# A change to a kernel

A Trainium2 kernel in raw Bass. Each change is traced through the code before it is run; then its result is given, and at the end why.

## The inputs

From the reference program:

~~~python
D_MODEL = 1024
BATCH = 1
SEQ = 1024
DEPTH = 2
GRID_W = 64
Q_BLOCK = 128
HEAD_DIM = 64
EPS = 1e-6
ROPE_THETA = 10000.0
A_HEADS = 8
A_KV_HEADS = 2
A_GROUPS = A_HEADS // A_KV_HEADS
A_Q = A_HEADS * HEAD_DIM
A_KV = A_KV_HEADS * HEAD_DIM
A_OUT = A_Q
B_HEADS = 8
B_NOPE = 64
B_ROPE = 32
B_V = 64
B_Q_LORA = 256
B_KV_LORA = 128
B_OUT = B_HEADS * B_V
C_HEADS = 16
C_KV_HEADS = 4
C_GROUPS = C_HEADS // C_KV_HEADS
C_Q = C_HEADS * HEAD_DIM
C_KV = C_KV_HEADS * HEAD_DIM
WINDOW = 128
EVEN_IN = A_Q + 2 * A_KV + A_OUT + B_Q_LORA + B_KV_LORA + B_ROPE + B_OUT
EVEN_MIX = A_OUT + B_OUT
ODD_IN = C_Q + 2 * C_KV + C_Q
ODD_MIX = C_Q
N_EVEN = (DEPTH + 1) // 2
N_ODD = DEPTH // 2
DEPTH_2 = 1
CHUNK = 64
D_MIX = D_MODEL
D_LRU = D_MIX // 2
LRU_BLOCKS = 8
LRU_BLOCK = D_LRU // LRU_BLOCKS
CONV_WIDTH = 4
LRU_C = 8.0
GLA_HEADS = 4
GLA_DV = (D_MIX - D_LRU) // GLA_HEADS
GLA_DK = GLA_DV // 2
GLA_K = GLA_HEADS * GLA_DK
GLA_V = GLA_HEADS * GLA_DV
GATE_RANK = 16
GATE_TAU = 16.0
def setup_inputs(seed=0):
    out = dict(first_inputs(seed))
    for name, value in second_inputs(seed + 1).items():
        if name != "x":
            out[name + "_2"] = value
    return out
def setup_inputs(seed=0):
    import zlib
    import numpy as np
    out = dict(_drawn_inputs(seed))
    spreads = {}
    factors = {'norm_w': 8.0,
     'a_q_norm': 8.0,
     'a_k_norm': 8.0,
     'b_q_lora_norm': 8.0,
     'b_kv_lora_norm': 8.0,
     'c_sink': 8.0,
     'norm1_2': 2.899,
     'lru_ba_2': 36.326,
     'lru_bi_2': 32.542,
     'gla_b_alpha_2': 8.0,
     'gla_norm_2': 6.818,
     'norm2_2': 4.29,
     'final_norm_2': 7.767,
     'conv_b_2': 3.217}
    for name, (base, spread) in spreads.items():
        noise = np.random.default_rng([zlib.crc32(name.encode()), seed]).standard_normal(out[name].shape)
        drawn = base * np.exp(spread * noise) if base else spread * noise
        out[name] = __import__('jax').numpy.asarray(drawn.astype(out[name].dtype))
    for name, factor in factors.items():
        out[name] = (out[name] * factor).astype(out[name].dtype)
    return out
~~~

## The kernel

This version passes the check below. Parts that the changes do not touch are left out, as marked.

~~~python
from contextlib import ExitStack
import numpy as np
import concourse.bass as bass
from concourse import mybir
F32 = mybir.dt.float32
F32R = mybir.dt.float32r
ALU = mybir.AluOpType
ACT = mybir.ActivationFunctionType
AX_X = mybir.AxisListType.X
P = 128
SEQ = 1024
DM = 1024
TT = SEQ // P
DT = DM // P
HALF = 512
HD = 64
# ... lines 17 to 22 left out
C_HEADS, C_KV = 16, 4
# ... lines 24 to 29 left out
WIN = 3 * P
# ... lines 31 to 33 left out
def shape_constants():
# ... lines 35 to 47 left out
    at = angles(tok, B_ROPE)
    ang_b = np.tile(np.concatenate([at, at]), (4, 1))
    rel = np.arange(WIN)[None, :] - P - np.arange(P)[:, None]
# ... lines 51 to 56 left out
    at, where = 0, {}
# ... lines 58 to 60 left out
    return np.ascontiguousarray(np.concatenate([v.astype(f) for v in parts.values()], 1)), where
class Signal:
    def __init__(self, sem, known):
        self.sem, self.known, self.n, self.values = sem, known, 0, {}
    def up(self, *key, by=1):
        self.n += by
        self.values[key] = self.n
        return self.sem, by
    def landed(self, *key):
        return self.up(*key, by=16)
    def at(self, *key):
        return self.sem, (1 if self.known is None else self.known[key])
    def all_so_far(self):
        return self.sem, self.n
    def steps(self, *names):
        return [Step(self, name) for name in names]
# ... lines 77 to 79 left out
    def up(self, *key):
        return self.chain.up(self.name, *key)
    def at(self, *key):
        return self.chain.at(self.name, *key)
def rows(i, n=P):
    return slice(i * n, (i + 1) * n)
def halves(h):
    return slice(h * HALF, (h + 1) * HALF)
def build(nc, d, where, known):
# ... lines 89 to 91 left out
    def signal(name):
        signals[name] = Signal(ctx.enter_context(nc.semaphore(name)), known[name] if known else None)
        return signals[name]
    BASE = 16512
    def place(name, kb, shape, dt=F32):
        return nc.alloc_sbuf_tensor_at(name, shape, dt, offset=BASE + int(kb * 1024))
# ... lines 98 to 100 left out
    ps = ctx.enter_context(nc.psum_tensor("ps", [P, 8, HALF], F32))
# ... lines 102 to 125 left out
    MIX = place("MIX", 79.5, [P, DT, SEQ])
# ... lines 127 to 132 left out
    class Stage:
        def __init__(self, x, squares, high, low):
            self.x, self.sq, self.high, self.low = x, squares, high, low
# ... lines 136 to 145 left out
    def cols(w, c0, m=P):
        v = w.rearrange("(k p) n -> p k n", p=P)
        return lambda dst: [(dst, v[:, :, c0:c0 + m])]
# ... lines 149 to 153 left out
    def own_places(name, *kbs):
        return tuple(place(f"{name}{i}", kb, [P, DT, P], F32 if i == 0 else F32R)[:, :, :] for i, kb in enumerate(kbs))
# ... lines 156 to 166 left out
    def act_high(t):
        raw, high, _ = places(t)
# ... lines 169 to 174 left out
        act.activation(high[:, :, :], raw[:, :, :], ACT.Copy).then_inc(*w_high.up(t))
    def pool_low(t):
        raw, high, low = places(t)
        pool.wait_ge(*w_high.at(t))
        pool.tensor_tensor(low[:, :, :], raw[:, :, :], high[:, :, :].bitcast(F32), ALU.subtract).then_inc(*w_low.up(t))
    def pe_feature(t, k, high, low):
# ... lines 181 to 187 left out
        terms = ((both, high), (both, low)) if w.stacked else ((wh, high), (wh, low), (wl, high))
# ... lines 189 to 194 left out
    def pe_tile(t, high, low, made=None, beside=None):
        for k in range(tiles[t].kt):
            if made:
                pe.wait_ge(*made(k))
            pe_feature(t, k, high, low)
            if beside:
                beside(k)
    def pe_two_tiles(first, second, high, low, made):
        for k in range(DT - 2):
            pe.wait_ge(*made(k))
            pe_feature(first, k, high, low)
            pe_feature(second, k, high, low)
        for t in (first, second):
            for k in range(DT - 2, DT):
                pe.wait_ge(*made(k))
                pe_feature(t, k, high, low)
    def act_evict(t, dst, func=ACT.Copy, scale=1.0):
# ... lines 212 to 219 left out
    EVEN_GATES = [tile(cols(even_in, c0 + i * P)) for i in range(4) for c0 in (E_GA, E_GB)]
# ... lines 221 to 232 left out
    B_PARTS = [("n", 0), ("k", 0), ("r", 0), ("r", 1), ("n", 1), ("k", 1), ("n", 2), ("k", 2), ("n", 3), ("k", 3)]
# ... lines 234 to 248 left out
    S_GATES = [tile(cols(second_in, c0 + i * P)) for c0 in (S_LG, S_G) for i in range(4)]
# ... lines 250 to 295 left out
    def dve_spread(n, rc, at=FIRST, spot=None):
# ... lines 297 to 301 left out
    def pe_spread(n, at=FIRST, spot=None, bank=6):
# ... lines 303 to 309 left out
    def dve_normalize(n, gain, shift, turned=None, at=FIRST):
        dve.wait_ge(*spread_turned.at(turned or n))
        for f in range(DT + 1):
# ... lines 313 to 317 left out
            if f:
                p = f - 1
                dve.wait_ge(*n_high.at(n, p))
                dve.scalar_tensor_tensor(at.low[:, p, :], T1[:, p % 2, :], shift[:, p:p + 1] if shift is not None else 0.0,
                                         at.high[:, p, :].bitcast(F32), ALU.add, ALU.subtract).then_inc(*n_low.up(n, p))
    def act_normalize(n, shift, beside={}, at=FIRST):
        for f in range(DT):
# ... lines 325 to 327 left out
            act.activation(at.high[:, f, :], T1[:, f % 2, :], ACT.Identity,
                           bias=shift[:, f:f + 1] if shift is not None else 0.0).then_inc(*n_high.up(n, f))
    m_high, m_low = signal("m_high"), signal("m_low")
    def act_split_mix(n, mix):
        for f in range(DT):
            act.activation(HH[:, f, :], mix(f), ACT.Copy).then_inc(*m_high.up(n, f))
    def dve_split_mix(n, mix):
        for f in range(DT):
            dve.wait_ge(*m_high.at(n, f))
            dve.tensor_tensor(HL[:, f, :], mix(f), HH[:, f, :].bitcast(F32), ALU.subtract).then_inc(*m_low.up(n, f))
# ... lines 338 to 469 left out
    def act_start():
# ... lines 471 to 479 left out
        for f in range(DT):
            act.wait_ge(*x_turned.at(f))
            act.activation(X[:, f, :], pair(2 * (f % 2)), ACT.Copy).then_inc(*x_copied.up(f))
# ... lines 483 to 541 left out
    def act_modulate():
        act.wait_ge(*mod_made.at(0, "gain"))
        for f in range(DT):
            if f % 2 == 0:
# ... lines 546 to 548 left out
                act.activation(T1[:, 0, :], XN[:, f, :], ACT.Identity, bias=MOD[:, f:f + 1],
# ... lines 550 to 553 left out
            act.activation(HH[:, f, :], T1[:, f % 2, :], ACT.Copy).then_inc(*n_high.up(0, f))
# ... lines 555 to 563 left out
    CQH, CQL = place("CQH", 35, [P, 2, SEQ], F32R), place("CQL", 15, [P, 2, SEQ], F32R)
    CKH, CKL = place("CKH", 23, [P, 1, SEQ], F32R), place("CKL", 27, [P, 1, SEQ], F32R)
    KRR = place("KRR", 31, [P, SEQ])
    tables_in = signal("tables_in")
    rope_mm, rope_turned = signal("rope_pe").steps("mm", "turned")
    rope_swapped = [signal("rope_swapped0"), signal("rope_swapped1")]
    rope_copied, rope_sr = signal("rope_act").steps("copied", "sr")
    rope_ms, rope_rc, rope_spread, rope_parts, rope_added, rope_done = signal("rope_dve").steps(
        "ms", "rc", "spread", "parts", "added", "done")
    va_turned, va_copied, krs_high, krs_low = signal("va_turned"), signal("va_copied"), signal("krs_high"), signal("krs_low")
    lat_summed, lat_turned = signal("lat_pe").steps("summed", "turned")
    lat_copied, lat_sr, lat_high = signal("lat_act").steps("copied", "sr", "high")
    lat_ms, lat_rc, lat_spread, lat_scaled, lat_low = signal("lat_dve").steps("ms", "rc", "spread", "scaled", "low")
# ... lines 577 to 616 left out
    def act_rope_copy(t, r, gain, rows_=slice(0, P), square=True, G=None):
        g = (G if G is not None else RG0)[rows_, (r + 1) % 2, :]
        act.wait_ge(*w_used.at(t))
        if not square:
            act.activation(g, pair(2 * (t % 2), rows_), ACT.Copy, scale=gain).then_inc(*ev_act.up(t))
            return
        act.activation(g, pair(2 * (t % 2), rows_), ACT.Copy, scale=gain).then_inc(*rope_copied.up(r))
# ... lines 624 to 698 left out
    def act_latent(c):
        t = EVEN_LAT[c]
        act.wait_ge(*w_used.at(t))
        act.activation(LAT[:, c, :], pair(2 * (t % 2)), ACT.Copy).then_inc(*lat_copied.up(c))
# ... lines 703 to 707 left out
    def act_latent_highs():
        for j, hi in enumerate((CQH[:, 0, :], CQH[:, 1, :], CKH[:, 0, :])):
            act.wait_ge(*lat_scaled.at(j))
            act.activation(hi, LAT[:, j, :], ACT.Copy).then_inc(*lat_high.up(j))
    def act_even_proj():
# ... lines 713 to 715 left out
        for j, t in enumerate(EVEN_PROJ):
# ... lines 717 to 726 left out
            elif j == 12:
                act.activation(KRS[0:32, :], KRR[0:32, :], ACT.Copy).then_inc(*krs_high.up(0))
                act.activation(KRS[32:64, :], KRR[0:32, :], ACT.Copy).then_inc(*krs_high.up(1))
# ... lines 730 to 742 left out
            elif j == 4:
                act.wait_ge(*w_used.at(t))
                act.activation(RWD[0:B_ROPE, :], pair(2 * (t % 2), slice(B_ROPE, 2 * B_ROPE)), ACT.Copy).then_inc(
# ... lines 746 to 773 left out
    def dve_latents():
        for j, (hi, lo, gain) in enumerate(((CQH[:, 0, :], CQL[:, 0, :], col["q_lora"][:, 0:1]),
# ... lines 776 to 781 left out
        for j, (hi, lo) in enumerate(((CQH[:, 0, :], CQL[:, 0, :]), (CQH[:, 1, :], CQL[:, 1, :]), (CKH[:, 0, :], CKL[:, 0, :]))):
            dve.wait_ge(*lat_high.at(j))
            dve.tensor_tensor(lo, LAT[:, j, :], hi.bitcast(F32), ALU.subtract).then_inc(*lat_low.up(j))
# ... lines 785 to 824 left out
    gated, ri_moved = signal("gated"), signal("ri_moved")
# ... lines 826 to 829 left out
    mixed, ri_wide, v_high, v_low, pool_gated, pool_q_high, *pool_lows = pool_made.steps(
        "mixed", "ri_wide", "v_high", "v_low", "gated", "q_high", "q_low", "k_low", "r_low")
    first_lows = signal("first_low").steps("q_low", "k_low", "r_low")
# ... lines 833 to 837 left out
    def two(name, first, second, shape):
        return [place(f"{name}{i}", kb, shape, F32R) for i, kb in enumerate((first, second))]
# ... lines 840 to 853 left out
    A.mix = lambda h: h // 2
# ... lines 855 to 857 left out
    A.values = lambda h: VA[:, :, rows(h // 4, HD)]
# ... lines 859 to 873 left out
    B.mix = lambda h: 4 + h // 2
# ... lines 875 to 877 left out
    B.values = lambda h: VB[:, :, rows(h, HD)]
# ... lines 879 to 881 left out
    def act_query(D, h, piece):
        g, base = D.tag, (h % 2) * HD
        if piece < 2:
            if h >= 2 and piece == 0:
                act.wait_ge(*s_done.at(g, 8 * (h - 2) + 7))
            act.activation(D.QD1[h % 2][rows(piece, HD), :], D.q(h), ACT.Copy).then_inc(*q_high.up(g, h, piece))
        elif piece == 2:
            act.activation(D.KS[h % 2][base:base + HD, :], KN[base:base + HD, h // 2, :], ACT.Copy).then_inc(*k_high.up(g, h))
        else:
            src, at = QR[rows(h % 4, 32), h // 4, :], rope_parts_of(h)[piece - 3]
            act.activation(D.QRS[h % 2][at:at + 32, :], src, ACT.Copy).then_inc(*r_high.up(g, h, piece - 3))
# ... lines 893 to 897 left out
    def rest_query(eng, D, h, piece):
        g, base = D.tag, (h % 2) * HD
        q_low, k_low, r_low = lows(h)
        if piece < 2:
            eng.wait_ge(*(pool_q_high if D.queries_by_pool and h else q_high).at(g, h, 1))
            eng.tensor_tensor(D.QD2[h % 2][rows(piece, HD), :], D.q(h), D.QD1[h % 2][base:base + HD, :].bitcast(F32),
                              ALU.subtract).then_inc(*q_low.up(g, h, piece))
        elif piece == 2:
            eng.wait_ge(*k_high.at(g, h))
            eng.tensor_tensor(D.KS[h % 2][HD - base:2 * HD - base, :], KN[base:base + HD, h // 2, :],
                              D.KS[h % 2][base:base + HD, :].bitcast(F32), ALU.subtract).then_inc(*k_low.up(g, h))
# ... lines 909 to 914 left out
    def pool_values(D, h):
# ... lines 916 to 920 left out
        pool.tensor_copy(v[:, :, 0:HD], D.values(h)).then_inc(*v_high.up(g, h))
        pool.wait_ge(*v_high.at(g, h))
        pool.tensor_tensor(v[:, :, HD:P], D.values(h), v[:, :, 0:HD].bitcast(F32), ALU.subtract).then_inc(*v_low.up(g, h))
    def pe_dense(D, banks_free):
        g = D.tag
        for s in range(N + 4):
# ... lines 927 to 953 left out
            if s >= 4:
# ... lines 955 to 962 left out
                for k in range(4 * (s % 2), 4 * (s % 2) + 4):
                    for n, pt in enumerate((D.PTH, D.PTL)):
                        last = pe.matmul(ps[:, 6 + pg % 2, 0:2 * P], D.VS[D.v_of(h)][:, k, :], pt[pg % 2][:, k, :],
# ... lines 966 to 971 left out
    def dve_dense(D):
        g = D.tag
        for s in range(N + 6):
# ... lines 975 to 994 left out
            if s >= 7 and s % 2 == 1:
# ... lines 996 to 998 left out
                if not D.gate_by_pool:
                    mix = MIX[o, D.mix(h), rows(pg % 4, 2 * P)]
                    dve.wait_ge(*pv_done.at(g, pg))
                    dve.tensor_tensor(mix, ps[0:HD, 6 + pg % 2, 2 * P:4 * P], mix, ALU.mult).then_inc(*gated.up(g, pg))
                dve.wait_ge(*ot_done.at(g, pg))
                if pg >= 2:
                    dve.wait_ge(*mixed.at(g, pg - 2))
                dve.tensor_tensor(D.O2[o, pg % 2, :], ps[0:HD, 6 + pg % 2, 0:2 * P], D.OT[o, pg % 2, :],
                                  ALU.add).then_inc(*o2_done.up(g, pg))
    def act_dense(D, beside=None):
        g = D.tag
        for s in range(N + 6):
            c = slice(s % 4, s % 4 + 1)
            if 2 <= s < N + 2:
# ... lines 1013 to 1015 left out
                for j in range(2):
                    act.wait_ge(*t_done.at(g, p, j))
                    act.activation(D.PTH[p // 2 % 2][:, 4 * j:4 * j + 4, rows(p % 2)],
                                   ps[:, 4 + j, :].rearrange("p (k n) -> p k n", k=4), ACT.Copy).then_inc(*h_out.up(g, p, j))
            if s < N:
# ... lines 1021 to 1023 left out
                act.activation(D.PR[:, s % 3, :], pair(2 * (s % 2)), ACT.Exp, bias=NM[:, c],
                               accum_out=RS[:, c]).then_inc(*e_done.up(g, s))
            if s >= 6 and s % 2 == 0:
                pg = (s - 5) // 2
                act.wait_ge(*pv_done.at(g, pg))
                if D.gate_by_pool:
                    if pg:
                        act.wait_ge(*pool_gated.at(g, pg - 1))
                    act.activation(D.RIS[rows(pg // 4 % 2, HD), :], ps[0:HD, 6 + pg % 2, 2 * P:4 * P],
                                   ACT.Copy).then_inc(*ri_moved.up(g, pg))
                if pg >= 2:
                    act.wait_ge(*o2_done.at(g, pg - 2))
                act.activation(D.OT[rows(pg // 4 % 2, HD), pg % 2, :], ps[HD:P, 6 + pg % 2, 0:2 * P],
                               ACT.Copy).then_inc(*ot_done.up(g, pg))
# ... lines 1038 to 1044 left out
    def pool_dense(D, beside=None):
        g = D.tag
        pool_values(D, 0)
        for s in range(N + 6):
# ... lines 1049 to 1056 left out
            if s >= 7 and s % 2 == 1:
# ... lines 1058 to 1060 left out
                mix = MIX[o, D.mix(h), rows(pg % 4, 2 * P)]
                if D.gate_by_pool:
                    pool.wait_ge(*ri_moved.at(g, pg))
                    pool_in_turn()
                    pool.tensor_tensor(mix, D.RIS[o, :], mix, ALU.mult).then_inc(*pool_gated.up(g, pg))
                else:
                    pool.wait_ge(*gated.at(g, pg))
                pool.wait_ge(*o2_done.at(g, pg))
                pool_in_turn()
                pool.tensor_tensor(mix, D.O2[o, pg % 2, :], mix, ALU.mult).then_inc(*mixed.up(g, pg))
# ... lines 1071 to 1087 left out
    def act_a_key(g):
# ... lines 1089 to 1091 left out
        act.activation(A.KS[g][rows(g, HD), :], QKA[rows(g, HD), 4, :], ACT.Copy).then_inc(*k_high.up("A", g))
# ... lines 1093 to 1096 left out
    def act_attention_a():
        def beside(s):
            if s in (16, 18):
                act_high(B_PROJ[(s - 16) // 2])
            elif s == 20:
                act.wait_ge(*uv_in.at())
                act.activation(UVH[:, :], UV[:, :], ACT.Copy).then_inc(*uv_high.up())
# ... lines 1104 to 1146 left out
    def pe_b_proj():
        pe.wait_ge(*e_done.at("A", N - 1))
        pe.wait_ge(*uv_low.at())
        for i, t in enumerate(B_PROJ):
            high, low = (CKH, CKL) if B_PARTS[i][0] == "k" else (CQH, CQL)
            pe_tile(t, high, low)
# ... lines 1153 to 1155 left out
    def act_b_proj():
        for i, t in enumerate(B_PROJ):
# ... lines 1158 to 1172 left out
            if VB_AFTER <= i < VB_AFTER + 4:
                for v in range(2 * (i - VB_AFTER), 2 * (i - VB_AFTER) + 2):
                    act.wait_ge(*vb_done.at(v))
                    act.activation(VB[:, v, :], ps[:, 4 + v % 2, :], ACT.Copy).then_inc(*vb_copied.up(v))
            if i == 8:
                act.wait_ge(*rope_added.at("B0"))
                act.wait_ge(*mixed.at("A", N // 2 - 1))
# ... lines 1180 to 1217 left out
    def sp_even_out():
        sp.wait_ge(*rope_added.at("B1"))
        sp_weights(EVEN_OUT[0])
        sp.wait_ge(*mixed.at("B", N // 2 - 1))
# ... lines 1222 to 1235 left out
    def act_even_out():
        act.wait_ge(*mixed.at("B", N // 2 - 1))
# ... lines 1238 to 1244 left out
    def dve_even_out():
        dve.wait_ge(*mixed.at("B", N // 2 - 1))
# ... lines 1247 to 1258 left out
    QC, KC = place("QC", 3, [P, DT, SEQ]), place("KC", 35, [P, 2, SEQ])
    VC, VFC = place("VC", 43, [P, TT, C_KV * HD]), place("VFC", 51, [P, 2, SEQ])
    vc_turned, vc_copied = signal("vc_turned"), signal("vc_copied")
# ... lines 1262 to 1266 left out
    def mix_pair(i, n):
        return GATE67[:, 0:26:25, rows(n)] if i == C_KV - 1 else MIX[:, 2 * i:2 * i + 2, rows(n)]
    def sp_odd_proj():
        for t in ODD_PROJ[:3]:
            sp_weights(t)
        sp.wait_ge(*ev_dve.at(EVEN_OUT[-1]))
        sp.dma_start(d["spill"], X[:, :, :]).then_inc(*x_spilled.landed(1))
        for i, t in enumerate(ODD_PROJ[3:]):
            sp_weights(t)
            if i == 0:
                sp.dma_start(AWAY[:, :], const("away")).then_inc(*c_tables.landed(0))
                sp.dma_start(SLOPE[:, :], const("slopes")).then_inc(*c_tables.landed(1))
                sp.dma_start(SINK[:, :], d["c_sink"][0:1, :].to_broadcast([P, C_HEADS])).then_inc(*c_tables.landed(2))
    def pe_odd_proj():
        pe_two_tiles(ODD_PROJ[0], ODD_PROJ[1], HH, HL, lambda k: n_low.at(1, k))
        for i, t in enumerate(ODD_PROJ):
            if i >= 2:
                pe_tile(t, HH, HL)
            if 4 <= i < 6:
                f = i - 4
                pe.wait_ge(*ev_act.at(ODD_KV[2 + f]))
                for t in range(TT):
                    last = pe.transpose(pair(4 + 2 * f)[:, rows(t)], VFC[:, f, rows(t)], IDENT[:, :])
                last.then_inc(*vc_turned.up(f))
    def act_odd_proj():
        act_two_tiles(ODD_PROJ[0])
        act_normalize(1, MOD[:, 24:32])
        act.activation(SP8[:, 0, :], col["lambda"], ACT.Abs).then_inc(*soft.up("abs"))
        act.wait_ge(*soft.at("abs"))
        act.activation(SP8[:, 1, :], SP8[:, 0, :], ACT.Exp, scale=-1.0).then_inc(*soft.up("exp"))
        def evict(i, t):
            if i < 4:
                act_evict(t, (KC, VFC)[i // 2][:, i % 2, :])
            elif i < 12:
                if i == 4:
                    act.wait_ge(*x_spilled.at(1))
# ... lines 1303 to 1309 stand in the diff
                    act.wait_ge(*w_used.at(t))
                act_evict(t, mix_of(i - 12), ACT.Silu)
        act_high(ODD_PROJ[2])
        evict(0, ODD_PROJ[0])
        evict(1, ODD_PROJ[1])
        for i, t in enumerate(ODD_PROJ):
            if i >= 2:
                if i + 1 < len(ODD_PROJ):
                    act_high(t + 1)
                evict(i, t)
    def pool_odd_proj():
        for i, t in enumerate(ODD_PROJ):
            pool_low(t)
            if 12 <= i < 16:
                pool.wait_ge(*w_low.at(t))
                if i == 12:
                    pool.wait_ge(*c_tables.at(2))
                    pool.wait_ge(*n_low.at(1, DT - 1))
                pool_c_bias(0, i - 12)
                pool.wait_ge(*c_bias.at(0, i - 12))
    def dve_odd_proj():
        dve_normalize(1, GS[:, 1, :], MOD[:, 24:32])
        lam, terms = col["lambda"], 9
        dve.wait_ge(*soft.at("exp"))
        dve.tensor_scalar(SP8[:, 2, :], SP8[:, 1, :], 2.0, None, ALU.add).then_inc(*soft.up("two"))
        dve.wait_ge(*soft.at("two"))
        dve.reciprocal(SP8[:, 3, :], SP8[:, 2, :]).then_inc(*soft.up("over"))
        dve.wait_ge(*soft.at("over"))
        dve.tensor_tensor(SP8[:, 4, :], SP8[:, 1, :], SP8[:, 3, :], ALU.mult).then_inc(*soft.up("z"))
        dve.wait_ge(*soft.at("z"))
        dve.tensor_tensor(SP8[:, 5, :], SP8[:, 4, :], SP8[:, 4, :], ALU.mult).then_inc(*soft.up("zz"))
        dve.memset(SP8[:, 6, :], 1.0 / (2 * terms + 1)).then_inc(*soft.up("sum", terms))
        dve.wait_ge(*soft.at("zz"))
        for k in range(terms - 1, -1, -1):
            dve.wait_ge(*soft.at("sum", k + 1))
            dve.tensor_tensor(SP8[:, 6, :], SP8[:, 6, :], SP8[:, 5, :], ALU.mult).then_inc(*soft.up("times", k))
            dve.wait_ge(*soft.at("times", k))
            dve.tensor_scalar(SP8[:, 6, :], SP8[:, 6, :], 1.0 / (2 * k + 1), None, ALU.add).then_inc(*soft.up("sum", k))
        dve.wait_ge(*soft.at("sum", 0))
        dve.tensor_tensor(SP8[:, 6, :], SP8[:, 6, :], SP8[:, 4, :], ALU.mult).then_inc(*soft.up("atanh"))
        dve.tensor_scalar(SP8[:, 7, :], lam, -1.0, 0.0, ALU.mult, ALU.max).then_inc(*soft.up("max"))
        dve.wait_ge(*soft.at("max"))
        dve.scalar_tensor_tensor(SP8[:, 7, :], SP8[:, 6, :], 2.0, SP8[:, 7, :], ALU.mult, ALU.add).then_inc(*soft.up("plus"))
        dve.wait_ge(*soft.at("plus"))
        for j, f in enumerate((-LRU_C, -2 * LRU_C, LRU_C)):
            dve.tensor_scalar(NSP[:, j, :], SP8[:, 7, :], f, None, ALU.mult).then_inc(*soft.up("scaled", j))
        for f in range(2):
            dve.wait_ge(*vc_turned.at(f))
            dve.tensor_copy(VC[:, :, rows(f)], pair(4 + 2 * f).rearrange("p (t n) -> p t n", t=TT)).then_inc(*vc_copied.up(f))
        dve.wait_ge(*c_tables.at(2))
        dve.tensor_scalar(NSINK[:, :], SINK[:, :], -1.0, None, ALU.mult).then_inc(*c_sinks.up())
        for r in range(2):
            dve.wait_ge(*c_key_high.at(0, r))
            dve.tensor_tensor(C_KL[0][rows(r, HD), :], KC[0:HD, 0, :], C_KH[0:HD, 0, :].bitcast(F32),
                              ALU.subtract).then_inc(*c_key_low0.up(0, r))
        for t in range(2):
            dve.wait_ge(*c_query_high.at(t))
            dve.tensor_tensor(C_QL[:, t, :], QC[:, t, :], C_QH[t][:, :].bitcast(F32), ALU.subtract).then_inc(
                *c_query_low0.up(t))
    NG = C_KV * TT
    NU = 2 * NG
# ... lines 1371 to 1392 stand in the diff
    def key_low_of(i):
        return (c_key_low if i else c_key_low0).at(i, 1)
    def query_low_of(t):
        return (c_query_low if t >= 2 else c_query_low0).at(t)
    def c_pool_in_turn():
        pool.wait_ge(*c_pool.all_so_far())
    def pe_c_scores(u):
        g, p = u // 2, u % 2
        i, n = g // TT, g % TT
        lo, hi, _ = window(n)
        w, t, keys = (hi - lo) * P, 2 * i + p, slice(lo * P, hi * P)
        if n == 0:
            if p == 0:
                pe.wait_ge(*key_low_of(i))
            pe.wait_ge(*query_low_of(t))
        high, low = C_QH[t % 4], C_QL[:, t, :]
        for m, (q, k) in enumerate(((high, C_KH[:, i, :]), (low, C_KH[:, i, :]), (high, C_KL[i]))):
            for j in range(2):
                if u and m == 0:
                    pe.wait_ge(*c_biased.at(u - 1, j))
                r = rows(j, HD)
                last = pe.matmul(ps[:, j, 0:w], q[r, rows(n)], k[r, keys], start=(m == 0), stop=(m == 2))
                if m == 2:
                    last.then_inc(*c_scored.up(u, j))
    def pe_c_turn(u):
        p = u % 2
        lo, hi, _ = window(u // 2 % TT)
        nk = hi - lo
        pe.wait_ge(*c_raised.at(u, 1))
        if u >= 2:
            pe.wait_ge(*c_low.at(u - 2))
        for j in range(2):
            for k in range(nk):
                last = pe.transpose(ps[:, 2 + 2 * p + j, rows(k)], C_PR[:, 2 * p + j, rows(3 - nk + k)], IDENT[:, :])
        last.then_inc(*c_turned.up(u))
# ... lines 1428 to 1434 stand in the diff
    def pe_c_values(g):
        i, n = g // TT, g % TT
        lo, hi, _ = window(n)
        pe.wait_ge(*c_low.at(2 * g + 1))
# ... lines 1439 to 1449 stand in the diff
        pe.wait_ge(*ev_act.at(ODD_PROJ[-2]))
        for u in range(NU + 4):
            if u < NU:
                pe_c_scores(u)
            if u == 1:
                pe.wait_ge(*ev_act.at(ODD_PROJ[-1]))
            if 1 <= u <= NU:
                pe_c_turn(u - 1)
            if u % 2 == 1 and 3 <= u < NU + 3:
                pe_c_spread((u - 3) // 2)
            if u % 2 == 0 and 4 <= u:
                pe_c_values((u - 4) // 2)
    def dve_c_bias(u, j):
        g, hd = u // 2, 2 * (u % 2) + j
        i, n = g // TT, g % TT
        lo, hi, b0 = window(n)
        w = (hi - lo) * P
        dve.wait_ge(*c_scored.at(u, j))
        if u >= 2:
            dve.wait_ge(*c_raised.at(u - 2, j))
        if n == 0:
            dve.wait_ge(*c_bias.at(i, hd))
        dve.tensor_tensor_reduce(C_SB[:, hd, WIN - w:WIN], ps[:, j, 0:w], BF[i % 2][:, hd, b0:b0 + w], -1.0,
                                 NSINK[:, 4 * i + hd:4 * i + hd + 1], ALU.add, ALU.min,
                                 C_NM[:, g % 2, hd:hd + 1]).then_inc(*c_biased.up(u, j))
# ... lines 1475 to 1481 stand in the diff
        high, _ = of_pair(u, C_PTH)
        dve.wait_ge(*c_high.at(u))
        dve.tensor_tensor(low, turned, high.bitcast(F32), ALU.subtract).then_inc(*c_low.up(u))
    def dve_c_inverse(g):
        dve.wait_ge(*c_raised.at(2 * g + 1, 1))
# ... lines 1487 to 1509 stand in the diff
            if u % 2 == 0 and 2 <= u <= NU:
                dve_c_inverse((u - 2) // 2)
            if u < NU:
                dve_c_bias(u, 0)
# ... lines 1514 to 1532 stand in the diff
        if i:
            act.wait_ge(*c_raised.at(16 * i - 1, 1))
        act.activation(C_SB[:, :, WIN:WIN + 1], NSINK[:, 4 * i:4 * i + 4].unsqueeze(2), ACT.Copy).then_inc(*c_sink.up(i))
    def act_c_raise(u, j):
        g, hd = u // 2, 2 * (u % 2) + j
        lo, hi, _ = window(g % TT)
        c0 = WIN - (hi - lo) * P
        act.wait_ge(*c_biased.at(u, j))
        if u >= 2:
            act.wait_ge(*c_turned.at(u - 2))
        act.activation(C_PR[:, hd, c0:WIN + 1], C_SB[:, hd, c0:WIN + 1], ACT.Exp, bias=C_NM[:, g % 2, hd:hd + 1], scale=-1.0,
                       accum_out=C_RS[:, g % 2, hd:hd + 1]).then_inc(*c_raised.up(u, j))
    def act_c_high(u):
        high, turned = of_pair(u, C_PTH)
        act.wait_ge(*c_turned.at(u))
        if u >= 4:
# ... lines 1549 to 1556 stand in the diff
            if u % 16 == 0 and u < NU:
                act_c_sinks(u // 16)
                act.wait_ge(*c_sink.at(u // 16))
            if u < NU:
                act_c_raise(u, 0)
                act_c_raise(u, 1)
            if 1 <= u <= NU:
# ... lines 1564 to 1585 stand in the diff
            pool.wait_ge(*c_biased.at(16 * (i - 1) - 1, 1))
        c_pool_in_turn()
        pool.tensor_scalar(BF[i % 2][:, hd, :], AWAY[:, :], SLOPE[:, 4 * i + hd:4 * i + hd + 1], None, ALU.mult).then_inc(
            *c_bias.up(i, hd))
# ... lines 1590 to 1601 stand in the diff
    def pool_c_wide(g):
        pool.wait_ge(*c_inverse.at(g))
        if g:
            pool.wait_ge(*c_spread.at(g - 1))
# ... lines 1606 to 1633 stand in the diff
                    pool_c_values(i)
            elif u % 16 == 6 and u < NU:
                c_pool_in_turn()
                pool_low(ODD_OUT[0])
                pool.wait_ge(*w_low.at(ODD_OUT[0]))
    SQG = place("SQG", 47, [P, 3, SEQ])
    SCALE = SQX[:, 1, :]
    sg_made, sg_summed = signal("sg_made"), signal("sg_summed")
    rc_squared, scale_copied, gains_made = signal("rc_squared"), signal("scale_copied"), signal("gains_made")
    def sp_odd_out():
        sp.wait_ge(*c_values.at(C_KV - 1))
        sp_weights(ODD_OUT[0])
        sp.wait_ge(*c_mixed.at(NG - 1))
        sp_weights(ODD_OUT[1])
        sp.dma_start(X[:, :, :], d["spill"]).then_inc(*x_back.landed(1))
        for t in ODD_OUT[2:]:
# ... lines 1650 to 1656 stand in the diff
        pe_stay_awake(8, 4)
        pe_token_sums(2, 4)
        pe_token_sums("gained", 5, SQG, sg_summed)
        pe_stay_awake(5, 0)
        pe_spread("gained")
        pe_stay_awake(3, 0)
        pe_spread(2, spot=SQX[:, 1, :], bank=4)
        pe_stay_awake(6, 0)
    def act_odd_out():
        act.wait_ge(*c_mixed.at(NG - 1))
        act_split_mix(1, mix_of)
        def gained(f, h=None):
            gain = col["final_norm"][:, f:f + 1]
            if h is None:
                act_square("gained", f, SQG, gain, sg_made, sg_summed)
            else:
                act_last_square("gained", h, SQG, gain, sg_made, sg_summed)
        act_out_tiles(ODD_OUT, 2, gained)
        act_root("gained")
        act_root(2)
    def pool_odd_out():
        c_pool_in_turn()
        for t in ODD_OUT[1:]:
            pool_low(t)
    def dve_odd_out():
        dve.wait_ge(*c_mixed.at(NG - 1))
        dve_split_mix(1, mix_of)
        dve_no_squares(2)
        dve_no_squares("gained", SQG, sg_summed)
        dve.tensor_tensor(GAINS[:, :], col["final_norm"], col["norm1"], ALU.mult).then_inc(*gains_made.up())
        dve.wait_ge(*x_back.at(1))
        for f, t in enumerate(ODD_OUT[:-1]):
# ... lines 1689 to 1722 left out
    lru_r, lru_i, lru_e, lru_th, lru_rt = signal("lru_act").steps("r", "i", "e", "th", "rt")
    lru_conv, lru_ix, lru_sq, lru_x, lru_h = signal("lru_dve").steps("conv", "ix", "sq", "x", "h")
    gla_mm, kd_turned, v_turned, state_mm = signal("gla_pe").steps("mm", "kd_turned", "v_turned", "state_mm")
    gla_z, gla_abs, gla_exp, gla_ln, gla_dec, gla_decay, v_copied = signal("gla_act").steps(
        "z", "abs", "exp", "ln", "dec", "decay", "v_copied")
    gla_lg, gla_bc, gla_left, gla_kd, kd_copied, state = signal("gla_dve").steps(
        "lg", "bc", "left", "kd", "kd_copied", "state")
    o_mm, o_sums, o_turned = signal("o_pe").steps("mm", "sums", "turned")
    o_sq, o_sr = signal("o_act").steps("sq", "sr")
    o_moved, o_ms, o_rc, o_spread, o_done, gate_mixed = signal("o_dve").steps("moved", "ms", "rc", "spread", "done", "mixed")
# ... lines 1733 to 1844 left out
    def act_recurrent(t):
# ... lines 1846 to 1848 left out
        act.activation(RG[:, :], pair(4), ACT.Sigmoid, bias=col["lru_ba"][:, t:t + 1]).then_inc(*lru_r.up(t))
        if t:
            act.wait_ge(*lru_h.at(t - 1))
        act.activation(IG[:, :], pair(6), ACT.Sigmoid, bias=col["lru_bi"][:, t:t + 1]).then_inc(*lru_i.up(t))
# ... lines 1853 to 1860 left out
    def act_log_gates():
        for f in range(2):
            act.wait_ge(*gla_mm.at(f))
            act.activation(LA[f][:, :], pair(4 + 2 * f), ACT.Identity, bias=col["b_alpha"][:, f:f + 1]).then_inc(*gla_z.up(f))
    def act_log_sigmoid(f):
# ... lines 1866 to 1870 left out
        act.activation(T3[f][:, :], T3[f][:, :], ACT.Ln, bias=1.0).then_inc(*gla_ln.up(f))
# ... lines 1872 to 1876 left out
    def act_values(f):
        act.wait_ge(*v_turned.at(f))
        act.activation(VT[:, :, rows(f)], pair(4 + 2 * (f % 2)).rearrange("p (t n) -> p t n", t=TT),
                       ACT.Copy).then_inc(*v_copied.up(f))
# ... lines 1881 to 1888 left out
    def act_mix_high(f):
        act.wait_ge(*gate_mixed.at(f))
        act.activation(HM[:, f, :], MIX[:, f, :], ACT.Copy).then_inc(*m_high.up(2, f))
    def act_scale():
        act.wait_ge(*spread_turned.at(2))
        act.activation(SCALE, pair(4), ACT.Copy).then_inc(*scale_copied.up())
# ... lines 1895 to 2094 left out
        act_out_tiles(S_OUT, 3, more, at=LAST)
# ... lines 2096 to 2111 left out
        dve_last_residual(t, at=LAST)
# ... lines 2113 to 2124 left out
    HC = [place(f"HC{c}", 3 + 32 * c, [P, 2, 2, HK, HALF], F32R) for c in range(2)]
    HS = {o: place(f"HS{o}", B_AT[o], [P, 2, HK, HALF], F32R) for o in (M3, M7, M6)}
    OPERAND = {M2: HC[0][:, 0], M4: HC[0][:, 1], M1: HC[1][:, 0], M5: HC[1][:, 1], M3: HS[M3][:, :], M7: HS[M7][:, :],
               M6: HS[M6][:, :]}
    RAW = [place("RAW0", B_AT[M6], [P, 2, HK, HALF]), place("RAW1", B_AT[M7], [P, 2, HK, HALF])]
    BR = {M3: place("BR", B_AT[M3] + 8, [P, HK, HALF]), M4: RAW[1][:, 0], M1: RAW[1][:, 1], M6: RAW[0][:, 1], M7: RAW[1][:, 1]}
    CG, CU = place("CG", 107, [P, SEQ]), place("CU", 111, [P, SEQ])
    OW = place("OW", 131.5, [P, DM])
    A_OW = [[place(f"{n}{i}", kb, [P, SEQ], F32R) for n, kb in zip(("AH", "AL", "OWH", "OWL"), kbs)]
# ... lines 2134 to 2185 left out
    def act_weight_high(j, o):
# ... lines 2187 to 2195 left out
        act.activation(WSH[:, q % RING, :, :], src, ACT.Copy).then_inc(*ws_high.up(q))
# ... lines 2197 to 2205 left out
    def act_block_high(f):
        c, i = divmod(f, HK)
        act.wait_ge(*b_raw.at(f))
        act.activation(HC[c][:, :, 0, i, :], RAW[c][:, :, i, :], ACT.Copy).then_inc(*b_high.up("block", f))
    def dve_block_low(f):
        c, i = divmod(f, HK)
        dve.wait_ge(*b_high.at("block", f))
        dve.tensor_tensor(HC[c][:, :, 1, i, :], RAW[c][:, :, i, :], HC[c][:, :, 0, i, :].bitcast(F32),
                          ALU.subtract).then_inc(*b_low.up("block", f))
    def dve_operand_sum(o):
# ... lines 2216 to 2218 left out
        else:
            dve.wait_ge(*b_low.at("block", DT - 1))
# ... lines 2221 to 2224 left out
    def act_operand_high(o):
        if o in (M4, M1):
            act.wait_ge(*ws_used.at(at_use(NPLAIN - 1, 3)))
        for i, c in enumerate(CHUNKS):
            act.wait_ge(*b_sum.at(o, i))
            act.activation(OPERAND[o][:, 0, c, :], BR[o][:, c, :], ACT.Copy).then_inc(*b_high.up(o, i))
# ... lines 2231 to 2235 left out
    def pe_plain(j, g, k):
# ... lines 2237 to 2240 left out
        if j == 0:
            pe.wait_ge(*b_low.at("block", k))
# ... lines 2243 to 2327 left out
    def act_a_high(j, h):
# ... lines 2329 to 2331 left out
        act.activation(buffers(j)[0][:, halves(h)], CU[:, halves(h)], ACT.Copy).then_inc(*a_high.up(j, h))
    def act_copy_products(j, o):
        act.wait_ge(*ws_used.at(at_use(j, o)))
        for i, dst in enumerate({M3: (CG[:, N2], CU[:, N2]), M5: (CG[:, N1],), M2: (CU[:, N1],)}[o]):
            act.wait_ge(*(product_made if o == M5 or i == 0 and o == M3 else a_low).at(j - 1, last_half(j - 1)))
            act.activation(dst, ps[:, BANK[o], :], ACT.Copy).then_inc(*m_copied.up(j, o, i))
    def act_out_high(j):
# ... lines 2339 to 2343 left out
        act.activation(buffers(j)[2][:, :], OW[:, :], ACT.Copy).then_inc(*ow_high.up(j))
# ... lines 2345 to 2428 left out
    def dve_add(j, name, after, dst, a, b, op=ALU.add, copied=None, waits=()):
# ... lines 2430 to 2517 left out
    x_gained, out_act = signal("end_act").steps("gained", "out")
# ... lines 2519 to 2547 left out
    def act_end():
        for f in range(DT):
            act.wait_ge(*y_added.at(LAST_Y, f))
            act_square(4, f, at=LAST)
            act.activation(XG[:, f, :], LAST.x[:, f, :], ACT.Copy, scale=col["final2"][:, f:f + 1]).then_inc(*x_gained.up(f))
        act_root(4)
        act.wait_ge(*rc_made.at(4))
        for t in range(1, TT, 2):
            act.wait_ge(*out_turned.at(t))
            act.activation(OUT[:, t, :], pair(PAIRS[t % 4]), ACT.Copy, scale=RC[:, t:t + 1]).then_inc(*out_act.up(t))
# ... lines 2558 to 2636 left out
    return {name: s.values for name, s in signals.items()}
_INS = ["x", "c", "norm_w", "ada_w", "ada_b", "even_w_in", "a_q_norm", "a_k_norm", "b_q_lora_norm", "b_kv_lora_norm",
        "b_w_uq", "b_w_uk", "b_w_uv", "even_w_out", "odd_w_in", "c_sink", "odd_w_out", "final_norm", "norm1_2",
# ... lines 2640 to 2658 left out
~~~

## The check

Each version is built for the chip and then run in the instruction-level simulator with its race detector on. The run must end, and the outputs must be finite and agree with the reference within bounds. A version can fail by a data race, a semaphore race, a deadlock, NaN or inf, wrong values, a read of memory that it has not written, or a refusal by the build. The simulator fills memory that was never written with NaN and refuses most reads of bytes that still belong to an earlier tile.

## Change 1, to the kernel above

~~~diff
--- before.py
+++ after.py
@@ -1303,7 +1303,7 @@
                 act_evict(t, QC[:, i - 4, :], scale=HD ** -0.5)
             else:
                 if i == 12:
-                    act_c_keys(0)
+                    act_c_keys()
                 elif i < 15:
                     act_c_query(i - 13)
                 if i == 19:
@@ -1371,22 +1371,21 @@
     C_KH, C_QL = place("C_KH", 59, [P, C_KV, SEQ], F32R), place("C_QL", 3, [P, DT, SEQ], F32R)
     C_KL = [place(f"C_KL{i}", kb, [P, SEQ], F32R) for i, kb in enumerate((107.5, 149.75, 153.75, 157.75))]
     C_QH = [place(f"C_QH{i}", kb, [P, SEQ], F32R) for i, kb in enumerate((51, 55, 161.75, 165.75))]
-    C_VS = place("C_VS", 169.75, [P, 2, TT, P], F32R)
-    C_PTH, C_PTL = place("C_PTH", 177.75, [P, 2, 3, 4, P], F32R), place("C_PTL", 189.75, [P, 2, 3, 4, P], F32R)
+    C_VS = [place("C_VS0", 117.5, [P, TT, 5, HD], F32R), place("C_VS1", 169.75, [P, TT, 5, HD], F32R)]
+    C_PTH, C_PTL = place("C_PTH", 179.75, [P, 2, 3, 2, 2, P], F32R), place("C_PTL", 191.75, [P, 2, 3, 2, 2, P], F32R)
     C_SB, C_PR = place("C_SB", 143.5, [P, 4, WIN + 1]), place("C_PR", 133.5, [P, 4, WIN + 1])
-    C_OT, C_O2 = place("C_OT", 139.53125, [P, HALF]), [place("C_O20", 141.53125, [P, 2 * P]), place("C_O21", 117.75, [P, 2 * P])]
     AWAY, C_RID, C_G = place("AWAY", 75, [P, WIN]), place("C_RID", 76.5, [P, 2 * P]), place("C_G", 77.5, [P, 2, 2 * P])
     BF = [place("BF0", 111.5, [P, 4, WIN]), place("BF1", 127.5, [P, 4, WIN])]
-    C_RS, C_RI, C_NM = (place(n, 117.5 + 0.03125 * i, [P, 2, 4]) for i, n in enumerate(("C_RS", "C_RI", "C_NM")))
+    C_RS, C_RI, C_NM = (place(n, 139.75 + 0.03125 * i, [P, 2, 4]) for i, n in enumerate(("C_RS", "C_RI", "C_NM")))
     c_tables = signal("c_tables")
     c_scored, c_turned, c_spread, c_summed = signal("c_scored"), signal("c_turned"), signal("c_spread"), signal("c_summed")
-    c_biased, c_low, c_inverse, c_gated, c_added, c_key_low0, c_query_low0, c_sinks = signal("c_dve").steps(
-        "biased", "low", "inverse", "gated", "added", "key_low0", "query_low0", "sinks")
-    c_raised, c_high, c_moved, c_key_high, c_query_high, c_sink = signal("c_act").steps(
-        "raised", "high", "moved", "key_high", "query_high", "sink")
+    c_biased, c_low, c_inverse, c_mixed, c_key_low0, c_query_low0, c_sinks = signal("c_dve").steps(
+        "biased", "low", "inverse", "mixed", "key_low0", "query_low0", "sinks")
+    c_raised, c_high, c_key_high, c_query_high, c_sink, c_moved = signal("c_act").steps(
+        "raised", "high", "key_high", "query_high", "sink", "moved")
     c_pool = signal("c_pool")
-    c_mixed, c_wide, c_bias, c_v_high, c_values, c_key_low, c_query_low = c_pool.steps(
-        "mixed", "wide", "bias", "v_high", "values", "key_low", "query_low")
+    c_wide, c_gated, c_bias, c_v_clear, c_v_high, c_values, c_next_key, c_next_query, c_key_low, c_query_low = c_pool.steps(
+        "wide", "gated", "bias", "v_clear", "v_high", "values", "next_key", "next_query", "key_low", "query_low")
     def window(n):
         lo, hi = max(n - 1, 0), min(n + 2, TT)
         return lo, hi, (P if n == 0 else 0)
@@ -1428,7 +1427,7 @@
     def pe_c_spread(g):
         pe.wait_ge(*c_wide.at(g))
         if g:
-            pe.wait_ge(*c_gated.at(g - 1))
+            pe.wait_ge(*c_moved.at(g - 1))
         for t in range(2):
             last = pe.transpose(ps[:, 7, rows(t)], C_RID[:, rows(t)], IDENT[:, :])
         last.then_inc(*c_spread.up(g))
@@ -1439,11 +1438,15 @@
         if n == 0:
             pe.wait_ge(*c_values.at(i))
         if g:
-            pe.wait_ge(*c_added.at(g - 1))
-        for k in range(hi - lo):
-            for m, pt in enumerate((C_PTH, C_PTL)):
-                last = pe.matmul(ps[:, 6, :], C_VS[:, i % 2, lo + k, :], pt[:, g % 2, k, :, :].rearrange("p h n -> p (h n)"),
-                                 start=(k == 0 and m == 0), stop=(k == hi - lo - 1 and m == 1))
+            pe.wait_ge(*c_mixed.at(g - 1))
+        v = C_VS[i % 2][:, :, :, :].rearrange("p t b n -> p t (b n)")
+        nk = hi - lo
+        for k in range(nk):
+            for m, (c0, pt) in enumerate(((0, C_PTH), (2, C_PTH), (0, C_PTL))):
+                for e in range(2):
+                    a = HD * (c0 + 1 - e)
+                    last = pe.matmul(ps[:, 6, 0:2 * P], v[:, lo + k, a:a + P], pt[:, g % 2, k, e, :, :].rearrange("p t n -> p (t n)"),
+                                     start=(k == 0 and m == 0 and e == 0), stop=(k == nk - 1 and m == 2 and e == 1))
         last.then_inc(*c_summed.up(g))
     def pe_attention_c():
         pe.wait_ge(*vc_copied.at(1))
@@ -1475,7 +1478,7 @@
     def of_pair(u, pt):
         lo, hi, _ = window(u // 2 % TT)
         nk, p = hi - lo, u % 2
-        return (pt[:, u // 2 % 2, 0:nk, 2 * p:2 * p + 2, :].rearrange("p k h n -> p h k n"),
+        return (pt[:, u // 2 % 2, 0:nk, :, p, :].rearrange("p k h n -> p h k n"),
                 ps[:, 2 + 2 * p:4 + 2 * p, 0:nk * P].rearrange("p h (k n) -> p h k n", k=nk))
     def dve_c_low(u):
         low, turned = of_pair(u, C_PTL)
@@ -1487,23 +1490,12 @@
         if g >= 2:
             dve.wait_ge(*c_wide.at(g - 2))
         dve.reciprocal(C_RI[:, g % 2, :], C_RS[:, g % 2, :]).then_inc(*c_inverse.up(g))
-    def dve_c_gate(g):
+    def dve_c_mix(g):
         i, n = g // TT, g % TT
-        dve.wait_ge(*c_spread.at(g))
-        if g >= 2:
-            dve.wait_ge(*c_mixed.at(g - 2))
-        dve.tensor_tensor(C_G[:, g % 2, :].rearrange("p (t n) -> p t n", t=2),
-                          ps[:, 7, 0:2 * P].rearrange("p (t n) -> p t n", t=2), mix_pair(i, n),
-                          ALU.mult).then_inc(*c_gated.up(g))
-    def dve_c_add(g):
-        dve.wait_ge(*c_moved.at(g))
-        if g >= 2:
-            dve.wait_ge(*c_mixed.at(g - 2))
-        for e in range(2):
-            high, low = (x.rearrange("p (t e n) -> p e t n", t=2, e=2)[:, e]
-                         for x in (ps[0:HD, 6, :], C_OT[0:HD, :]))
-            last = dve.tensor_tensor(C_O2[g % 2][rows(e, HD), :].rearrange("p (t n) -> p t n", t=2), high, low, ALU.add)
-        last.then_inc(*c_added.up(g))
+        dve.wait_ge(*c_gated.at(g))
+        dve.wait_ge(*c_summed.at(g))
+        dve.tensor_tensor(mix_pair(i, n), ps[:, 6, 0:2 * P].rearrange("p (t n) -> p t n", t=2),
+                          C_G[:, g % 2, :].rearrange("p (t n) -> p t n", t=2), ALU.mult).then_inc(*c_mixed.up(g))
     def dve_attention_c():
         dve.wait_ge(*c_sinks.at())
         for u in range(NU + 6):
@@ -1514,19 +1506,13 @@
                 dve_c_bias(u, 1)
             if 2 <= u < NU + 2:
                 dve_c_low(u - 2)
-            if u % 2 == 0 and 4 <= u < NU + 4:
-                dve_c_gate((u - 4) // 2)
             if u % 2 == 1 and 5 <= u < NU + 5:
-                dve_c_add((u - 5) // 2)
-    def act_c_keys(i):
-        base = (i % 2) * HD
+                dve_c_mix((u - 5) // 2)
+    def act_c_keys():
         for r in range(2):
-            act.activation(C_KH[rows(r, HD), i, :], KC[base:base + HD, i // 2, :], ACT.Copy).then_inc(*c_key_high.up(i, r))
+            act.activation(C_KH[rows(r, HD), 0, :], KC[0:HD, 0, :], ACT.Copy).then_inc(*c_key_high.up(0, r))
     def act_c_query(t):
-        if t >= 4:
-            act.wait_ge(*c_scored.at(2 * (8 * (t // 2 - 2) + 7) + t % 2, 1))
-        else:
-            act.wait_ge(*vc_turned.at(1))
+        act.wait_ge(*vc_turned.at(1))
         act.activation(C_QH[t % 4][:, :], QC[:, t, :], ACT.Copy).then_inc(*c_query_high.up(t))
     def act_c_sinks(i):
         act.wait_ge(*c_sinks.at())
@@ -1549,8 +1535,10 @@
             act.wait_ge(*c_summed.at(u // 2 - 2))
         act.activation(high, turned, ACT.Copy).then_inc(*c_high.up(u))
     def act_c_move(g):
-        act.wait_ge(*c_summed.at(g))
-        act.activation(C_OT[0:HD, :], ps[HD:P, 6, :], ACT.Copy).then_inc(*c_moved.up(g))
+        act.wait_ge(*c_spread.at(g))
+        if g >= 2:
+            act.wait_ge(*c_mixed.at(g - 2))
+        act.activation(C_G[:, g % 2, :], ps[:, 7, 0:2 * P], ACT.Copy).then_inc(*c_moved.up(g))
     def act_attention_c():
         act.wait_ge(*w_used.at(ODD_PROJ[-1]))
         for u in range(NU + 5):
@@ -1564,22 +1552,20 @@
                 act_c_high(u - 1)
             if u % 2 == 0 and 4 <= u < NU + 4:
                 act_c_move((u - 4) // 2)
-            i = u // 16 + 1
-            if i < C_KV:
-                if u % 16 == 5:
-                    act_c_keys(i)
-                elif u % 16 in (7, 9):
-                    act_c_query(2 * i + (u % 16 - 7) // 2)
-            elif u % 16 == 5 and u < NU:
+            if u == 16 * (C_KV - 1) + 5:
                 act_high(ODD_OUT[0])
+    def pool_c_clear(b):
+        for block in (0, 2, 4):
+            c_pool_in_turn()
+            pool.memset(C_VS[b][:, :, block, :].bitcast(F32), 0.0).then_inc(*c_v_clear.up(b, block))
     def pool_c_values(i):
-        v = C_VS[:, i % 2, :, :]
+        v = C_VS[i % 2]
         if i >= 2:
             pool.wait_ge(*c_summed.at(TT * (i - 1) - 1))
         c_pool_in_turn()
-        pool.tensor_copy(v[:, :, 0:HD], VC[:, :, rows(i, HD)]).then_inc(*c_v_high.up(i))
+        pool.tensor_copy(v[:, :, 1, :], VC[:, :, rows(i, HD)]).then_inc(*c_v_high.up(i))
         c_pool_in_turn()
-        pool.tensor_tensor(v[:, :, HD:P], VC[:, :, rows(i, HD)], v[:, :, 0:HD].bitcast(F32),
+        pool.tensor_tensor(v[:, :, 3, :], VC[:, :, rows(i, HD)], v[:, :, 1, :].bitcast(F32),
                            ALU.subtract).then_inc(*c_values.up(i))
     def pool_c_bias(i, hd):
         if i >= 2:
@@ -1590,12 +1576,20 @@
     def pool_c_keys(i):
         base = (i % 2) * HD
         for r in range(2):
-            pool.wait_ge(*c_key_high.at(i, 1))
             c_pool_in_turn()
             pool.tensor_tensor(C_KL[i][rows(r, HD), :], KC[base:base + HD, i // 2, :],
                                C_KH[base:base + HD, i, :].bitcast(F32), ALU.subtract).then_inc(*c_key_low.up(i, r))
+    def pool_c_next_keys(i):
+        base = (i % 2) * HD
+        for r in range(2):
+            c_pool_in_turn()
+            pool.tensor_copy(C_KH[rows(r, HD), i, :], KC[base:base + HD, i // 2, :]).then_inc(*c_next_key.up(i, r))
+    def pool_c_next_query(t):
+        if t >= 4:
+            pool.wait_ge(*c_scored.at(2 * (8 * (t // 2 - 2) + 7) + t % 2, 1))
+        c_pool_in_turn()
+        pool.tensor_copy(C_QH[t % 4][:, :], QC[:, t, :]).then_inc(*c_next_query.up(t))
     def pool_c_query(t):
-        pool.wait_ge(*c_query_high.at(t))
         c_pool_in_turn()
         pool.tensor_tensor(C_QL[:, t, :], QC[:, t, :], C_QH[t % 4][:, :].bitcast(F32), ALU.subtract).then_inc(
             *c_query_low.up(t))
@@ -1606,28 +1600,34 @@
         c_pool_in_turn()
         pool.tensor_copy(C_RID[:, :].rearrange("p (h n) -> p h n", h=4),
                          C_RI[:, g % 2, :].unsqueeze(2).to_broadcast([P, 4, HD])).then_inc(*c_wide.up(g))
-    def pool_c_mix(g):
+    def pool_c_gate(g):
         i, n = g // TT, g % TT
-        mix = mix_pair(i, n)
-        pool.wait_ge(*c_added.at(g))
+        pool.wait_ge(*c_moved.at(g))
         c_pool_in_turn()
-        pool.tensor_tensor(mix, C_O2[g % 2][:, :].rearrange("p (t n) -> p t n", t=2),
-                           C_G[:, g % 2, :].rearrange("p (t n) -> p t n", t=2), ALU.mult).then_inc(*c_mixed.up(g))
+        g_ = C_G[:, g % 2, :].rearrange("p (t n) -> p t n", t=2)
+        pool.tensor_tensor(g_, g_, mix_pair(i, n), ALU.mult).then_inc(*c_gated.up(g))
     def pool_attention_c():
         pool.wait_ge(*w_used.at(ODD_PROJ[-1]))
         pool.wait_ge(*vc_copied.at(1))
+        pool_c_clear(0)
         pool_c_values(0)
         for u in range(NU + 6):
             if u % 2 == 0 and 2 <= u <= NU:
                 pool_c_wide((u - 2) // 2)
-            if u % 2 == 1 and 5 <= u < NU + 5:
-                pool_c_mix((u - 5) // 2)
+            if u % 2 == 0 and 4 <= u < NU + 4:
+                pool_c_gate((u - 4) // 2)
+            if u == 5:
+                pool_c_clear(1)
             i = u // 16 + 1
             if i < C_KV:
                 if u % 16 in (1, 2, 3, 4):
                     pool_c_bias(i, u % 16 - 1)
+                elif u % 16 == 5:
+                    pool_c_next_keys(i)
                 elif u % 16 == 6:
                     pool_c_keys(i)
+                elif u % 16 in (7, 9):
+                    pool_c_next_query(2 * i + (u % 16 - 7) // 2)
                 elif u % 16 in (8, 10):
                     pool_c_query(2 * i + (u % 16 - 8) // 2)
                 elif u % 16 == 12:
@@ -1650,7 +1650,7 @@
             sp_weights(t)
     def pe_odd_out():
         pe_stay_awake(7, 0)
-        pe.wait_ge(*c_added.at(NG - 1))
+        pe.wait_ge(*c_mixed.at(NG - 1))
         pe_stay_awake(9, 2 * (ODD_OUT[0] % 2))
         for f, t in enumerate(ODD_OUT):
             pe_tile(t, HH, HL, made=(lambda k: m_low.at(1, k)) if f == 0 else None)
~~~

### Trace

1. Diff, hunk by hunk.
   - Odd-proj evict: `act_c_keys()` loses its index.
   - Placements: C_VS splits into C_VS0 at 117.5 and C_VS1 at 169.75. C_PTH moves to 179.75 and C_PTL to 191.75, reshaped `[P, 2, 3, 2, 2, P]`. C_OT and C_O2 go. C_RS, C_RI and C_NM move to 139.75.
   - Signals: `mixed` moves to DVE, `gated` to Pool, `moved` stays on ACT; `added` goes; `v_clear`, `next_key` and `next_query` are new.
   - PE spread waits `c_moved(g-1)`. PE values waits `c_mixed(g-1)` and issues six matmuls per key block into bank 6, columns 0:256.
   - `of_pair` indexes head parity, then pair.
   - DVE gate and add become `dve_c_mix`. ACT move copies bank 7 to C_G. Keys and queries for i>=1 go to Pool.
   - Pool gains clear, next keys, next query and gate. PE odd-out waits `c_mixed(NG-1)`.

2. Is the zero-block arithmetic right? In `a = HD * (c0 + 1 - e)`, c0=0 gives a=64 (high, zero) for e=0 and a=0 (zero, high) for e=1. c0=2 gives 192 (low, zero) and 128 (zero, low). Head 2p+e therefore lands on partition half e, column block p, and `of_pair` stores it as `[k, e=j, t=p, n]`. The products are high·high, low·high and high·low. The start flag falls on k=0, m=0, e=0 alone, over all 128 output partitions and 256 columns, so the later matmuls accumulate. The layout agrees with `mix_pair`.

3. Are the value operands written first? `pool_c_clear(0)` fills blocks 0, 2, 4; `pool_c_values(0)` fills 1 and 3. For buffer 1 the clear is at u=5 and values(1) at u=12. PE waits `c_values.at(i)` on the one Pool chain, whose `c_pool_in_turn` waits all earlier Pool work. For i=2, block writes wait `c_summed(7)`, the last use of i=0. That covers reuse.

4. Can keys or queries be read early? For i=1, next keys run at u=5, lows at u=6, queries at 7 and 9, and their lows at 8 and 10. Each waits the whole Pool chain. PE at u=16 waits `key_low_of(1)` and `query_low_of(2)`, which come later in that chain than the high copies. For t=4, the copy over C_QH[0] waits `c_scored(14, 1)`, its last score. Nothing is stale here.

5. Is there a wait cycle? For g=1: PE spread at u=5 waits moved(0); ACT move(0) at u=4 waits spread(0) from PE u=3. Pool gate(1) at u=6 waits moved(1); DVE mix(1) at u=7 waits gated(1) and summed(1); PE values(1) at u=6 waits mixed(0), made at DVE u=5. ACT move(2) at u=8 waits mixed(0). At the end, DVE mix(31) is at u=67, within NU+6. No cycle is formed.

6. PSUM and engine rules: bank 7 is written by PE and read by ACT, and the next spread waits moved. Bank 6 is written by PE and read by DVE, and the next values wait mixed. Pool now touches only C_G, MIX and other SBUF. DVE takes one PSUM input. All of this is legal by the Trainium skill's PSUM page (GpSimd has no PSUM access; VectorE takes at most one PSUM tensor).

7. Space, in KiB from BASE. C_VS0 is 8·5·64·4 = 10240 bytes, so 117.5 to 127.5, meeting BF1 exactly. C_PR ends at 133.5+6.015625 = 139.515625, below C_RS at 139.75, and C_NM ends at 139.84375. C_SB starts at 143.5. C_VS1 is 169.75 to 179.75. C_PTH is 2·3·2·2·128·4 = 12288 bytes, 179.75 to 191.75. C_PTL is 191.75 to 203.75; formerly it ended at 201.75.

8. What lies above 201.75? `mix_pair` for i=3 uses `GATE67[:, 0:26:25, rows(n)]`. Its definition is left out. Its index 0 must avoid MIX 0..5 (79.5 to 103.5) and C_KL0 (107.5), and the region from 3 to 79.5 is full of live buffers. With tiles of 1024 fp32 it starts at 103.5, the place of MIX[6]. Index 25 is then 103.5+100 = 203.5 to 207.5. In bytes the end is 16512+212480 = 228992, under 229376, leaving 384 bytes; it cannot be pushed much higher. So C_PTL (to 203.75) and gate tile 7 (from 203.5) share 256 bytes: C_PTL slot 1, k=2, e=1, t=1, n 64..127, against gate tokens 0..63.

9. Are those bytes live together? Gate 7 is evicted by ACT before attention (`mix_of(i - 12)`, i=19). At g=1, u=3 has nk=3, p=1: `dve_c_low(3)` writes k=2, e=1, t=1 of slot 1, replacing gate tokens 0..63 of tile 7. At g=24 `pool_c_gate` multiplies by them. Finite but wrong gates result. Again at g=24 `dve_c_mix` writes the mixed result over C_PTL's slot-1 tail, which PE reads for g=25.

10. Does anything order these crossings? `pool_c_gate(24)` reads GATE67 tokens 0..127 at Pool u=52 after moved(24). `dve_c_low(51)` (g=25, nk=3, p=1) writes the shared bytes at DVE u=53, ahead of `dve_c_mix(24)`, which alone waits gated(24). Its own waits are `c_high(51)` and those of bias 53: `c_scored(53)` and `c_raised(51)`. ACT high(51) is issued before move(24) and waits turned(51) and summed(23). PE scores(53) wait biased(52); values(24) before them wait mixed(23). None reaches gated(24). A DVE write and a Pool read of the same bytes are thus unordered.

11. Other first writes: region 117.5 to 127.5 before attention is held by lines left out; Pool waits `w_used(ODD_PROJ[-1])` first. That stays unjudged.

12. Weighing: the new layout, signals and matmuls hold. The 256-byte overlap of C_PTL with gate tile 7 makes values wrong, and it also creates an unordered DVE write against a Pool read at g=24/25. The race detector would meet that during the run, before outputs are compared; wrong values are the runner-up. The remaining doubt is the unseen GATE67 placement, which the neighbouring buffers almost force.

Verdict before the run: it fails with a data race (chance of passing: 14 in 100).

### Result

The version read memory that it had not written, or went out of bounds.

~~~text
RuntimeError: Attempt to read data for sbuf tensor GATE67_177 (id: 134) accessed memory that's potentially conflicting with
  - C_PTL_191 (line 97, 
~~~

## Trying a fix

Steps 7 to 9 found this fault: the message's `GATE67_177` and `C_PTL_191` are its two sharers of 203.5 to 203.75; the text is cut. Adjacent chunks can share a zero block, shrinking each `C_VS` to 33 blocks, so the buffers fit without new space.

~~~diff
--- before.py
+++ after.py
@@ -1372,6 +1372,6 @@
     C_KL = [place(f"C_KL{i}", kb, [P, SEQ], F32R) for i, kb in enumerate((107.5, 149.75, 153.75, 157.75))]
     C_QH = [place(f"C_QH{i}", kb, [P, SEQ], F32R) for i, kb in enumerate((51, 55, 161.75, 165.75))]
-    C_VS = [place("C_VS0", 117.5, [P, TT, 5, HD], F32R), place("C_VS1", 169.75, [P, TT, 5, HD], F32R)]
-    C_PTH, C_PTL = place("C_PTH", 179.75, [P, 2, 3, 2, 2, P], F32R), place("C_PTL", 191.75, [P, 2, 3, 2, 2, P], F32R)
+    C_VS = [place("C_VS0", 117.5, [P, 4 * TT + 1, HD], F32R), place("C_VS1", 169.75, [P, 4 * TT + 1, HD], F32R)]
+    C_PTH, C_PTL = place("C_PTH", 178, [P, 2, 3, 2, 2, P], F32R), place("C_PTL", 190, [P, 2, 3, 2, 2, P], F32R)
     C_SB, C_PR = place("C_SB", 143.5, [P, 4, WIN + 1]), place("C_PR", 133.5, [P, 4, WIN + 1])
     AWAY, C_RID, C_G = place("AWAY", 75, [P, WIN]), place("C_RID", 76.5, [P, 2 * P]), place("C_G", 77.5, [P, 2, 2 * P])
@@ -1440,11 +1440,11 @@
         if g:
             pe.wait_ge(*c_mixed.at(g - 1))
-        v = C_VS[i % 2][:, :, :, :].rearrange("p t b n -> p t (b n)")
+        v = C_VS[i % 2][:, :, :].rearrange("p b n -> p (b n)")
         nk = hi - lo
         for k in range(nk):
             for m, (c0, pt) in enumerate(((0, C_PTH), (2, C_PTH), (0, C_PTL))):
                 for e in range(2):
-                    a = HD * (c0 + 1 - e)
-                    last = pe.matmul(ps[:, 6, 0:2 * P], v[:, lo + k, a:a + P], pt[:, g % 2, k, e, :, :].rearrange("p t n -> p (t n)"),
+                    a = HD * (4 * (lo + k) + c0 + 1 - e)
+                    last = pe.matmul(ps[:, 6, 0:2 * P], v[:, a:a + P], pt[:, g % 2, k, e, :, :].rearrange("p t n -> p (t n)"),
                                      start=(k == 0 and m == 0 and e == 0), stop=(k == nk - 1 and m == 2 and e == 1))
         last.then_inc(*c_summed.up(g))
@@ -1556,7 +1556,6 @@
                 act_high(ODD_OUT[0])
     def pool_c_clear(b):
-        for block in (0, 2, 4):
-            c_pool_in_turn()
-            pool.memset(C_VS[b][:, :, block, :].bitcast(F32), 0.0).then_inc(*c_v_clear.up(b, block))
+        c_pool_in_turn()
+        pool.memset(C_VS[b][:, 0:4 * TT + 1:2, :].bitcast(F32), 0.0).then_inc(*c_v_clear.up(b))
     def pool_c_values(i):
         v = C_VS[i % 2]
@@ -1564,7 +1563,7 @@
             pool.wait_ge(*c_summed.at(TT * (i - 1) - 1))
         c_pool_in_turn()
-        pool.tensor_copy(v[:, :, 1, :], VC[:, :, rows(i, HD)]).then_inc(*c_v_high.up(i))
+        pool.tensor_copy(v[:, 1:4 * TT + 1:4, :], VC[:, :, rows(i, HD)]).then_inc(*c_v_high.up(i))
         c_pool_in_turn()
-        pool.tensor_tensor(v[:, :, 3, :], VC[:, :, rows(i, HD)], v[:, :, 1, :].bitcast(F32),
+        pool.tensor_tensor(v[:, 3:4 * TT + 1:4, :], VC[:, :, rows(i, HD)], v[:, 1:4 * TT + 1:4, :].bitcast(F32),
                            ALU.subtract).then_inc(*c_values.up(i))
     def pool_c_bias(i, hd):
~~~

Each `C_VS` takes 8.25 KiB, so `C_VS1` ends at 178 and `C_PTL` at 202, below 203.5. Even blocks are zero, 4t+1 holds high, 4t+3 low; the largest window uses blocks 31 and 32. The new risk is the strided indexing. A left-out tensor inside 117.5 to 125.75 or 201.75 to 202 could still clash, as could a later fault hidden by the stop. Passing is likelier than not. Chance of passing: 77 in 100.

The patched version passed the check.

The pass confirms that ending `C_PTL` at 202 removes the refused read, with the shared zero blocks giving right values; the patched version was not run on a chip. That the shared bytes are 203.5 to 203.75 still rests on the left-out definition of `GATE67`. The patch cures the fault and keeps the change's matmul scheme; it gives up only separate zero blocks at the ends of neighbouring chunks. No run tested its hunks apart.

## Why change 1 failed

The deciding rule is the check's own: most reads of bytes that belong to another tile are refused, whatever value they would give. Before the change `C_PTL` ended at 201.75, clear of the gate tile, so no ownership question arose. The refused read is likely `pool_c_gate(24)`, the first with i=3, though the message does not give the instruction. By the code a chip would be harmed, since the gate values are overwritten before use (not run).

The trace in hindsight. Steps 7 to 9 reached the cause. Step 12 went wrong: "The race detector would meet that during the run, before outputs are compared". It weighed a race against wrong values and left out the stated rule on reads of another tile's bytes.

Step 9 says "Finite but wrong gates result" without testing that read against the rule. Even the last such write before g=24, `dve_c_low(43)`, is ordered ahead of `pool_c_gate(24)`: it precedes `dve_c_inverse(24)` on DVE, whose `c_inverse` leads through `c_wide`, `c_spread` and `c_moved` to the gate. The refusal therefore needs no race.

The unordered pair of step 10, `dve_c_low(51)` against `pool_c_gate(24)`, holds on a recount of the printed waits, but that same gate read already meets the foreign bytes. It is a result of the same overlap, and the patched version does not have it.

To carry over. When a buffer grows or moves, compare its new range, and that of each neighbour it shifts, with every tensor still live on those bytes, strided views included. If an overlap is written before the other tensor's next read, test that read against the checker's ownership rule before forecasting a race or wrong values.
